# A change to a kernel

A Trainium2 kernel in Tile. Each change is traced through the code before it is run; then its result is given, and at the end why.

## The reference

~~~python
import math
import jax, jax.numpy as jnp
from jax import lax
import numpy as np
D_MODEL = 2048
BATCH = 1
SEQ = 1024
DEPTH = 1
ATT_HEADS = 8
ATT_QK_DIM = 64
ATT_V_DIM = 2 * ATT_QK_DIM
D_ATT = ATT_HEADS * ATT_V_DIM
D_ATT_QK = ATT_HEADS * 2 * ATT_QK_DIM
Q_BLOCK = 128
D_SSM = D_MODEL // 2
SSM_GROUP = 16
SSM_GROUPS = D_SSM // SSM_GROUP
SSM_STATE = 64
DT_MIN = 1e-3
DT_MAX = 1e-1
IN_SIZES = (D_ATT_QK, D_ATT_QK, D_ATT, D_ATT, D_SSM, D_SSM, D_MODEL, D_MODEL)
N_IN = sum(IN_SIZES)
RMS_EPS = 1e-6
kernel_name = "hybrid_diffattn_s5_gated_block"
def rms_norm(x, gain):
    xf = x.astype(jnp.float32)
    y = xf * lax.rsqrt(jnp.mean(xf * xf, axis=-1, keepdims=True) + RMS_EPS)
    return (y * gain.astype(jnp.float32)).astype(x.dtype)
def lambda_init_fn(layer_idx):
    return 0.8 - 0.6 * math.exp(-0.3 * layer_idx)
def diff_attention(q, k, v, lam):
    bsz, seq = q.shape[0], q.shape[1]
    n_blocks = seq // Q_BLOCK
    scale = ATT_QK_DIM ** -0.5
    q_blocks = q.reshape(bsz, n_blocks, Q_BLOCK, ATT_HEADS, 2, ATT_QK_DIM).swapaxes(0, 1)
    k_pos = jnp.arange(seq)
    def one_block(args):
        q_blk, blk = args
        s = jnp.einsum('bqhcd,bkhcd->bhcqk', q_blk, k).astype(jnp.float32) * scale
        q_pos = blk * Q_BLOCK + jnp.arange(Q_BLOCK)
        causal = k_pos[None, :] <= q_pos[:, None]
        s = jnp.where(causal, s, -jnp.inf)
        p = jax.nn.softmax(s, axis=-1)
        w = p[:, :, 0] - lam * p[:, :, 1]
        return jnp.einsum('bhqk,bkhe->bqhe', w.astype(v.dtype), v)
    out = lax.map(one_block, (q_blocks, jnp.arange(n_blocks)))
    return out.swapaxes(0, 1).reshape(bsz, seq, ATT_HEADS, ATT_V_DIM)
def s5_branch(u, lam_re, lam_im, log_dt, b_re, b_im, c_re, c_im, d_skip, w_glu, b_glu):
    f32 = jnp.float32
    bsz, seq, _ = u.shape
    uf = u.astype(f32).reshape(bsz, seq, SSM_GROUPS, SSM_GROUP)
    dt = jnp.exp(log_dt.astype(f32))[:, None]
    lr = lam_re.astype(f32)
    li = lam_im.astype(f32)
    mag = jnp.exp(lr * dt)
    ab_re = mag * jnp.cos(li * dt)
    ab_im = mag * jnp.sin(li * dt)
    nr = ab_re - 1.0
    ni = ab_im
    den = lr * lr + li * li
    coef_re = (nr * lr + ni * li) / den
    coef_im = (ni * lr - nr * li) / den
    br = b_re.astype(f32)
    bi = b_im.astype(f32)
    bb_re = coef_re[..., None] * br - coef_im[..., None] * bi
    bb_im = coef_re[..., None] * bi + coef_im[..., None] * br
    bu_re = jnp.einsum('bsgc,gpc->bsgp', uf, bb_re)
    bu_im = jnp.einsum('bsgc,gpc->bsgp', uf, bb_im)
    a_re = jnp.broadcast_to(ab_re[None, None], (1, seq, SSM_GROUPS, SSM_STATE))
    a_im = jnp.broadcast_to(ab_im[None, None], (1, seq, SSM_GROUPS, SSM_STATE))
    def combine(e1, e2):
        a1r, a1i, b1r, b1i = e1
        a2r, a2i, b2r, b2i = e2
        return (a2r * a1r - a2i * a1i,
                a2r * a1i + a2i * a1r,
                a2r * b1r - a2i * b1i + b2r,
                a2r * b1i + a2i * b1r + b2i)
    _, _, xs_re, xs_im = lax.associative_scan(combine, (a_re, a_im, bu_re, bu_im), axis=1)
    y = (jnp.einsum('bsgp,gcp->bsgc', xs_re, c_re.astype(f32))
         - jnp.einsum('bsgp,gcp->bsgc', xs_im, c_im.astype(f32)))
    y = y.reshape(bsz, seq, D_SSM) + d_skip.astype(f32) * u.astype(f32)
    y = jax.nn.gelu(y.astype(u.dtype))
    return y * jax.nn.sigmoid(y @ w_glu + b_glu)
def setup_inputs(seed: int = 0) -> dict:
    key = jax.random.key(seed)
    ks = jax.random.split(key, 24)
    f32 = jnp.float32
    L = DEPTH
    def nrm(k, shape, std):
        return jax.random.normal(k, shape, f32) * std
    n_idx = jnp.arange(SSM_STATE, dtype=f32)
    lam_re = -0.5 + nrm(ks[10], (L, SSM_GROUPS, SSM_STATE), 0.01)
    lam_im = math.pi * n_idx[None, None, :] + nrm(ks[11], (L, SSM_GROUPS, SSM_STATE), 0.01)
    log_dt = jax.random.uniform(ks[12], (L, SSM_GROUPS), f32,
                                minval=math.log(DT_MIN), maxval=math.log(DT_MAX))
    return {
        "x": jax.random.normal(ks[0], (BATCH, SEQ, D_MODEL), f32),
        "ln_gain": 1.0 + nrm(ks[1], (L, D_MODEL), 0.02),
        "w_in": nrm(ks[2], (L, D_MODEL, N_IN), D_MODEL ** -0.5),
        "q_norm_gain": 1.0 + nrm(ks[3], (L, ATT_QK_DIM), 0.02),
        "k_norm_gain": 1.0 + nrm(ks[4], (L, ATT_QK_DIM), 0.02),
        "lambda_q1": nrm(ks[5], (L, ATT_QK_DIM), 0.1),
        "lambda_k1": nrm(ks[6], (L, ATT_QK_DIM), 0.1),
        "lambda_q2": nrm(ks[7], (L, ATT_QK_DIM), 0.1),
        "lambda_k2": nrm(ks[8], (L, ATT_QK_DIM), 0.1),
        "subln_gain": 1.0 + nrm(ks[9], (L, ATT_V_DIM), 0.02),
        "ssm_lambda_re": lam_re,
        "ssm_lambda_im": lam_im,
        "ssm_log_dt": log_dt,
        "ssm_b_re": nrm(ks[13], (L, SSM_GROUPS, SSM_STATE, SSM_GROUP), (2.0 * SSM_GROUP) ** -0.5),
        "ssm_b_im": nrm(ks[14], (L, SSM_GROUPS, SSM_STATE, SSM_GROUP), (2.0 * SSM_GROUP) ** -0.5),
        "ssm_c_re": nrm(ks[15], (L, SSM_GROUPS, SSM_GROUP, SSM_STATE), (2.0 * SSM_STATE) ** -0.5),
        "ssm_c_im": nrm(ks[16], (L, SSM_GROUPS, SSM_GROUP, SSM_STATE), (2.0 * SSM_STATE) ** -0.5),
        "ssm_d": 1.0 + nrm(ks[17], (L, D_SSM), 0.1),
        "w_glu": nrm(ks[18], (L, D_SSM, D_SSM), D_SSM ** -0.5),
        "b_glu": nrm(ks[19], (L, D_SSM), 0.01),
        "w_proj_att": nrm(ks[20], (L, D_ATT, D_MODEL), D_ATT ** -0.5),
        "w_proj_ssm": nrm(ks[21], (L, D_SSM, D_MODEL), D_SSM ** -0.5),
        "w_out": nrm(ks[22], (L, D_MODEL, D_MODEL), D_MODEL ** -0.5),
    }
def reference(x, ln_gain, w_in, q_norm_gain, k_norm_gain, lambda_q1, lambda_k1, lambda_q2,
              lambda_k2, subln_gain, ssm_lambda_re, ssm_lambda_im, ssm_log_dt, ssm_b_re,
              ssm_b_im, ssm_c_re, ssm_c_im, ssm_d, w_glu, b_glu, w_proj_att, w_proj_ssm, w_out):
    bsz, seq, _ = x.shape
    splits = [int(s) for s in np.cumsum(IN_SIZES)[:-1]]
    for l in range(DEPTH):
        lam_init = lambda_init_fn(l)
        h = rms_norm(x, ln_gain[l])
        proj = h @ w_in[l]
        q, k, v, z_att, u, z_ssm, g_att, g_ssm = jnp.split(proj, splits, axis=-1)
        q = rms_norm(q.reshape(bsz, seq, ATT_HEADS, 2, ATT_QK_DIM), q_norm_gain[l])
        k = rms_norm(k.reshape(bsz, seq, ATT_HEADS, 2, ATT_QK_DIM), k_norm_gain[l])
        v = v.reshape(bsz, seq, ATT_HEADS, ATT_V_DIM)
        lam = (jnp.exp(jnp.sum(lambda_q1[l].astype(jnp.float32) * lambda_k1[l].astype(jnp.float32)))
               - jnp.exp(jnp.sum(lambda_q2[l].astype(jnp.float32) * lambda_k2[l].astype(jnp.float32)))
               + lam_init)
        attn = diff_attention(q, k, v, lam)
        attn = rms_norm(attn, subln_gain[l]) * (1.0 - lam_init)
        y_att = attn.reshape(bsz, seq, D_ATT) * jax.nn.silu(z_att)
        y_ssm = s5_branch(u, ssm_lambda_re[l], ssm_lambda_im[l], ssm_log_dt[l], ssm_b_re[l],
                          ssm_b_im[l], ssm_c_re[l], ssm_c_im[l], ssm_d[l], w_glu[l], b_glu[l])
        y_ssm = y_ssm.astype(x.dtype) * jax.nn.silu(z_ssm)
        merged = (jax.nn.sigmoid(g_att) * (y_att @ w_proj_att[l])
                  + jax.nn.sigmoid(g_ssm) * (y_ssm @ w_proj_ssm[l]))
        x = x + merged @ w_out[l]
    return x
_drawn_inputs = setup_inputs
def setup_inputs(seed=0):
    import zlib
    import numpy as np
    out = dict(_drawn_inputs(seed))
    spreads = {}
    factors = {'ln_gain': 4.846,
     'q_norm_gain': 8.0,
     'k_norm_gain': 8.0,
     'lambda_q1': 200.0,
     'lambda_q2': 3.864,
     'lambda_k2': 5.941,
     'subln_gain': 38.651,
     'ssm_lambda_re': 64.0,
     'ssm_lambda_im': 61.696,
     'ssm_log_dt': 62.12,
     'ssm_b_re': 64.0,
     'ssm_b_im': 64.0,
     'ssm_c_re': 64.0,
     'ssm_c_im': 64.0,
     'ssm_d': 4.386,
     'b_glu': 186.821}
    for name, (base, spread) in spreads.items():
        noise = np.random.default_rng([zlib.crc32(name.encode()), seed]).standard_normal(out[name].shape)
        drawn = base * np.exp(spread * noise) if base else spread * noise
        out[name] = __import__('jax').numpy.asarray(drawn.astype(out[name].dtype))
    for name, factor in factors.items():
        out[name] = (out[name] * factor).astype(out[name].dtype)
    return out
~~~

## The kernel

This version passes the check below. Parts that the changes do not touch are left out, as marked.

~~~python
import itertools
import math
from contextlib import ExitStack
import concourse.bass as bass
import concourse.tile as tile
from concourse import mybir
from concourse._compat import with_exitstack
from concourse.masks import make_identity
F32 = mybir.dt.float32
F32R = mybir.dt.float32r
I32 = mybir.dt.int32
AF = mybir.ActivationFunctionType
ALU = mybir.AluOpType
AX = mybir.AxisListType
PSUM = bass.MemoryType.PSUM
DRAM = bass.MemoryType.DRAM
P = 128
S = 1024
DM = 2048
H = 8
KT = DM // P
NT = S // P
G = 64
CH = 16
NST = 64
TC = 8
NPAIR = G // 2
NP = 1
WT = 512
TAIL = 3
FILL = (10, 9, 10, 9, 10, 9, 10, 9)
KINDS = (("q", 0, 4), ("k", 4, 8), ("v", 8, 12), ("za", 12, 16), ("u", 16, 20), ("zs", 20, 24),
         ("ga", 24, 32), ("gs", 32, 40))
ORDER = (4, 0, 5, 1, 6, 2, 7, 3)
LAG_T = 3.1
LAG_V = 4.5
LAG_S = 0.6
EPS = 1e-6
PACE = 27
WARM = 56
LAM_INIT = 0.8 - 0.6 * math.exp(-0.3 * 0)
NEG = -1.0e30
C_LNG = 0
C_GQ = C_LNG + KT
C_GK = C_GQ + 1
C_SUB = C_GK + 1
C_BGLU = C_SUB + 1
C_LRE = C_BGLU + 8
C_LIM = C_LRE + NPAIR
C_LDT = C_LIM + NPAIR
C_D = C_LDT + NPAIR
N_SMALL = C_D + NPAIR
@with_exitstack
def hybrid_block(ctx: ExitStack, tc: tile.TileContext, x_t, x_n, w_t, w_v, w_glu, w_pa, w_ps,
                 w_out, small, lams, ssm_bc, out):
    nc = tc.nc
    V, A, Q, T, D = nc.vector, nc.scalar, nc.gpsimd, nc.tensor, nc.sync
    def after(ins, other):
        tc.add_manual_dep(ins.ins, other.ins.name,
                          mybir.DependencyInfo(mybir.DependencyClass.Sync, mybir.DependencyReason.DATA),
                          reason="order of loads")
    const = ctx.enter_context(tc.tile_pool(name="const", bufs=1))
    dram = ctx.enter_context(tc.tile_pool(name="dram", bufs=1, space=DRAM))
    wps = []
    def w_s(n, k):
        return w_v[n - 8, k] if 8 <= n < 12 else w_t[n - 4 * (n >= 12), k]
    def split(hi, lo, src, eng=None):
        A.activation(hi, src, AF.Copy)
        (eng or V).tensor_tensor(lo, src, hi.bitcast(F32), ALU.subtract)
    def load_w(src, n, eng=None, pool=None):
        pool, bufs = (wps[0], 2) if pool is None else (pool, 4)
        raw = pool.tile([P, n, WT // n], F32, name="w_raw", tag="w_raw", bufs=bufs)
        D.dma_start(raw, src)
        hi = pool.tile([P, n, WT // n], F32R, name="w_hi", tag="w_hi")
        lo = pool.tile([P, n, WT // n], F32R, name="w_lo", tag="w_lo")
        split(hi, lo, raw, eng)
        return hi, lo
    def newton_rsqrt(pool, y, v, n):
        s = pool.tile(list(v.shape), F32, name=n + "_s", tag=n + "_s", bufs=1)
        yi = y.bitcast(I32)
        V.tensor_scalar(yi, v.bitcast(I32), 1, None, ALU.arith_shift_right)
        V.tensor_scalar(yi, yi, -1.0, float(0x5F3759DF), ALU.mult, ALU.add)
        for _ in range(4):
            V.tensor_tensor(s, y, y, ALU.mult)
            V.tensor_tensor(s, s, v, ALU.mult)
            V.tensor_scalar(s, s, -0.5, 1.5, ALU.mult, ALU.add)
            V.tensor_tensor(y, y, s, ALU.mult)
    def exact_exp(pool, out_, x, n):
        sh = list(x.shape)
        xc = pool.tile(sh, F32, name=n + "xc")
        kf = pool.tile(sh, F32, name=n + "kf")
        r = pool.tile(sh, F32, name=n + "r")
        p = pool.tile(sh, F32, name=n + "p")
        ki = pool.tile(sh, I32, name=n + "ki")
# ... lines 95 to 110 left out
    def exact_sincos(pool, sn, cs, th, n):
        sh = list(th.shape)
        def new(m):
            return pool.tile(sh, F32, name=n + m)
# ... lines 115 to 155 left out
    def cmul(eng, ore, oim, are, aim, bre, bim, t1, t2):
        eng.tensor_tensor(t1, are, bre, ALU.mult)
        eng.tensor_tensor(t2, aim, bim, ALU.mult)
        eng.tensor_tensor(ore, t1, t2, ALU.subtract)
        eng.tensor_tensor(t1, are, bim, ALU.mult)
        eng.tensor_tensor(t2, aim, bre, ALU.mult)
        eng.tensor_tensor(oim, t1, t2, ALU.add)
    sm = const.tile([P, N_SMALL], F32, name="sm")
    ident = const.tile([P, P], F32, name="ident")
    idr = const.tile([P, P], F32R, name="idr")
    maskr = const.tile([P, P], F32R, name="maskr")
    ones2 = const.tile([P, 2], F32, name="ones2")
    sel = const.tile([P, 160], F32R, name="sel")
    gqk = const.tile([P, 1], F32, name="gqk")
    sub8 = const.tile([P, 1], F32, name="sub8")
    nlam = const.tile([P, 1], F32, name="nlam")
    rstd = const.tile([P, NT], F32, name="rstd")
    pad = const.tile([P, 16], F32, name="pad")
    V.memset(pad, 0.0)
    d_k = dram.tile([H, P, S], F32, name="d_k")
    d_qs = [dram.tile([H, P, S], F32, name=f"d_q{i}") for i in range(2)]
    d_ks = [dram.tile([H, P, S], F32, name=f"d_k{i}") for i in range(2)]
    d_vs = [dram.tile([H, P, S], F32, name=f"d_v{i}") for i in range(2)]
    d_x = dram.tile([8, P, S], F32, name="d_x")
    d_u = dram.tile([8, P, S], F32, name="d_u")
    d_p = dram.tile([40, 4, P, 512], F32, name="d_p")
    d_za = dram.tile([H, P, S], F32, name="d_za")
    d_zs = dram.tile([8, P, S], F32, name="d_zs")
    d_ga = dram.tile([KT, P, S], F32, name="d_ga")
    d_gs = dram.tile([KT, P, S], F32, name="d_gs")
    d_yg = dram.tile([8, P, S], F32, name="d_yg")
    d_ys = [dram.tile([8, P, S], F32, name=f"d_ys{i}") for i in range(2)]
    d_ps = dram.tile([KT, P, S], F32, name="d_ps")
    d_o = dram.tile([H, P, S], F32, name="d_o")
    d_row = dram.tile([1, S], F32, name="d_row")
    d_rk = dram.tile([16, S], F32, name="d_rk")
    d_f = dram.tile([H, S], F32, name="d_f")
    d_kz = dram.tile([NPAIR, 32, 256], F32, name="d_kz")
# ... lines 194 to 199 left out
    with tc.tile_pool(name="mk", bufs=1) as mk:
        maskt = mk.tile([P, P], F32, name="maskt")
# ... lines 202 to 209 left out
    def act_half(pool, loader):
        ah = [pool.tile([P, 512], F32R, name="ah", tag=f"ah{k}") for k in range(8)]
        al = [pool.tile([P, 512], F32R, name="al", tag=f"al{k}") for k in range(8)]
        for k in range(8):
            loader(k, ah[k], al[k])
        return ah, al
    def run(steps):
        for _ in steps:
            pass
    def proj_steps(src, a, ps, eng=None, pool=None):
        ah, al = a
        for k in range(8):
            if k % 4 == 0:
                wh, wl = load_w(src[:, k:k + 4], 4, eng, pool)
            for n, (w, b) in enumerate(((wh, ah), (wh, al), (wl, ah))):
                yield T.matmul(ps, lhsT=w[:, k % 4], rhs=b[k], start=(k == 0 and n == 0),
                               stop=(k == 7 and n == 2))
    def bank(pool, tag="pc"):
        return lambda: pool.tile([P, 512], F32, name="pc", tag=tag)
    def ps_tile(t, ct, a, psum, blocks):
        tk = slice(t * 512, (t + 1) * 512)
        ps = psum()
        z = ev.tile([P, 512], F32, name="z", tag="z")
# ... lines 233 to 245 left out
    def branch_weights():
        def blocks():
            for n in range(2 * KT):
                for b in range(2):
                    yield load_w(w_ps[n % KT, :, 4 * b:4 * b + 4], 4, Q if n < 2 * KT - TAIL else V)
        it = blocks()
        queue = [next(it)]
        def take():
            queue.append(next(it, None))
            return queue.pop(0)
        return take
    def finished(src, t):
        def ld(k, hi, lo):
            for d_, s_ in zip((hi, lo), src):
                D.dma_start(d_.bitcast(F32), s_[k, :, t * 512:(t + 1) * 512])
        return ld
    A11, S2, S1, S3, A12, A22, S4 = range(7)
    act = ctx.enter_context(tc.tile_pool(name="act", bufs=1, side="right"))
    with ExitStack() as pa_ctx:
        wp = pa_ctx.enter_context(tc.tile_pool(name="wp", bufs=1, side="right"))
        post = pa_ctx.enter_context(tc.tile_pool(name="post", bufs=1, side="right"))
        hp_ctx = ExitStack()
        hpool = hp_ctx.enter_context(tc.tile_pool(name="hpool", bufs=1))
        acc = pa_ctx.enter_context(tc.tile_pool(name="acc", bufs=4, space=PSUM))
        sps_ctx = ExitStack()
        sps = sps_ctx.enter_context(tc.tile_pool(name="sps", bufs=1, space=PSUM))
        def pair_steps(src, w):
            blocks = []
            for i in range(4):
                raw = wp.tile([P, 512], F32, name="w_raw", tag="w_raw", bufs=5)
# ... lines 276 to 278 left out
            def value(x, y):
                t = wp.tile([P, 512], F32, name="value", tag="value", bufs=2)
                V.tensor_tensor(t, x, y, ALU.add)
                return t
            def parts(i, t):
                hi = wp.tile([P, 512], F32R, name="w_hi", tag=f"w_hi{i}")
                lo = wp.tile([P, 512], F32R, name="w_lo", tag=f"w_lo{i}")
                split(hi, lo, t)
                w[i] = (hi, lo)
# ... lines 288 to 304 left out
        def load_pair(src):
            w = {}
            run(pair_steps(src, w))
            return w
        def prepare(rows):
            for j in range(4):
                a21, a22 = rows[j][:, 512:1024], rows[4 + j][:, 512:1024]
                V.tensor_tensor(a21, a21, a22, ALU.subtract)
        def set_steps(rows, a, steps):
            hs, ls = a
            one, two = slice(0, 512), slice(512, 1024)
            def parts(i, j, x, g=None):
                pool, t = (act, 4 * i + j) if i < 2 else (hpool, f"{i}{j}")
                hi, lo = (pool.tile([P, 512], F32R, name=n, tag=f"{n}{t}") for n in ("ah", "al"))
                hs[i][j], ls[i][j] = hi, lo
                if g is None:
                    split(hi, lo, x)
                else:
                    A.activation(hi, x, AF.Copy, scale=g)
                    V.scalar_tensor_tensor(lo, x, g, hi.bitcast(F32), ALU.mult, ALU.subtract)
# ... lines 325 to 348 left out
        def new_set():
            return [None] * 7, [None] * 7
        def build_set(rows, steps):
            a = new_set()
            run(set_steps(rows, a, steps))
            return a
        def plain_blocks(rows, gain):
            blocks = {}
            for tag, k, t in ((S3, 0, 0), (A12, 0, 1), (A22, 4, 0), (S4, 4, 1)):
                for j in range(k, k + 4):
                    c = slice(t * 512, (t + 1) * 512)
                    D.dma_start(rows[j][:, c], x_t[:, j, c])
                    m = f"{tag}{j % 4}"
                    hi, lo = (hpool.tile([P, 512], F32R, name=y, tag=f"{y}{m}") for y in ("ah", "al"))
                    A.activation(hi, rows[j][:, c], AF.Copy, scale=gain(j))
                    V.scalar_tensor_tensor(lo, rows[j][:, c], gain(j), hi.bitcast(F32), ALU.mult, ALU.subtract)
                    blocks[k // 4, t, j % 4] = hi, lo
                yield blocks
        def plain_pair(n, steps):
            src = w_s(n, 0)
            def weights(i):
                raw = wp.tile([P, 512], F32, name="w_raw", tag="w_raw", bufs=5)
                D.dma_start(raw, src[:, i])
                hi, lo = (wp.tile([P, 512], F32R, name=x, tag=f"{x}{3 + i}") for x in ("w_hi", "w_lo"))
                split(hi, lo, raw)
                return hi, lo
# ... lines 375 to 377 left out
            ps = {o: acc.tile([P, 512], F32, name="acc", tag="acc") for o in ((0, 0), (1, 0), (0, 1), (1, 1))}
            for k, t in ((0, 0), (0, 1), (1, 0), (1, 1)):
# ... lines 380 to 382 left out
                for c in range(2):
                    if t == 0 and c == 1:
                        w[k, 1] = weights(at[k, 1])
                    for j in range(4):
                        hi, lo = blocks[k, t, j]
                        wh, wl = (x[:, j * P:(j + 1) * P] for x in w[k, c])
                        for m, (x, y) in enumerate(((wh, hi), (wh, lo), (wl, hi))):
                            T.matmul(ps[c, t], lhsT=x, rhs=y, start=(k == 0 and j == 0 and m == 0),
                                     stop=(k == 1 and j == 3 and m == 2), skip_group_check=True)
                    if k == 1:
                        st = post.tile([P, 512], F32, name="ps", tag="p1", bufs=2)
                        A.activation(st, ps[c, t], AF.Copy)
                        D.dma_start(d_p[n, out[c, t]], st)
        def gain(k):
            return sm[:, C_LNG + k:C_LNG + k + 1]
        def products(ps, i, a, w, start):
            hs, ls = a
            wh, wl = w[i]
            for j in range(4):
                c = slice(j * P, (j + 1) * P)
                for n, (x, y) in enumerate(((wh, hs), (wh, ls), (wl, hs))):
                    T.matmul(ps, lhsT=x[:, c], rhs=y[i][j], start=(start and j == 0 and n == 0),
                             stop=(j == 3 and n == 2), skip_group_check=True)
        pending = []
        def finish():
            if pending:
                pending.pop()()
        def pair(w, a, out11, out21, out22, out12):
            def bank():
                return acc.tile([P, 512], F32, name="acc", tag="acc")
            pa = bank()
            products(pa, A11, a, w, True)
            p1 = post.tile([P, 512], F32, name="p1", tag="p1", bufs=2)
            A.activation(p1, pa, AF.Copy)
            pb = bank()
            products(pb, S2, a, w, True)
            u2 = post.tile([P, 512], F32, name="u2", tag="u2", bufs=2)
            A.activation(u2, pb, AF.Copy)
# ... lines 421 to 423 left out
            pc = bank()
            products(pc, S1, a, w, True)
            V.tensor_tensor(pc, pc, p1, ALU.subtract)
            products(pb, S3, a, w, False)
            u3 = post.tile([P, 512], F32, name="u3", tag="u3")
            A.activation(u3, pb, AF.Copy)
            out22(pc, u3)
            def rest():
                products(pb, A22, a, w, False)
                out21(pb, p1)
                products(pc, S4, a, w, False)
                out12(pc, u2)
            pending.append(rest)
        def part(n, a, k, w=None):
            def copied(ps):
                st = post.tile([P, 512], F32, name="ps", tag="u3")
                A.activation(st, ps, AF.Copy)
                D.dma_start(d_p[n, 0], st)
            def done(i, op):
                def f(ps, u):
                    V.tensor_tensor(u, ps, u, op)
                    D.dma_start(d_p[n, i], u)
                return f
            pair(w or load_pair(w_s(n, k)), a, copied, done(1, ALU.add), done(2, ALU.subtract),
                 done(3, ALU.subtract))
        def whole(n, a, k, done, qp, rbc=None, w=None):
            at = ((0, 0), (0, 1), (1, 1), (1, 0))
            qs = {}
            if rbc is None:
                for i in range(4):
                    qs[i] = qp.tile([P, 512], F32, name="q", tag="q")
                    D.dma_start(qs[i], d_p[n, i])
            def other(i):
                if i not in qs:
                    c = i // 2
                    q = qp.tile([P, S], F32, name="q", tag="xr", bufs=8)
                    for t in range(2):
                        m = 2 * c + (t if c == 0 else 1 - t)
                        qs[m] = q[:, t * 512:(t + 1) * 512]
                        D.dma_start(qs[m], d_p[n, m])
                    V.tensor_tensor(q, q, rbc, ALU.mult)
                return qs[i]
            e = Q if rbc is None else V
            def first(ps):
                q = other(0)
                V.tensor_tensor(q, ps, q, ALU.add)
                done(*at[0], q)
            def second(ps, u):
                e.tensor_tensor(u, u, other(1), ALU.add)
                V.tensor_tensor(u, ps, u, ALU.add)
                done(*at[1], u)
            def taken(i):
                def f(ps, u):
                    e.tensor_tensor(u, u, other(i), ALU.subtract)
                    V.tensor_tensor(u, ps, u, ALU.subtract)
                    done(*at[i], u)
                return f
            pair(w or load_pair(w_s(n, k)), a, first, second, taken(2), taken(3))
        U = range(16, 20)
        rb_ctx = ExitStack()
        rbc = rb_ctx.enter_context(tc.tile_pool(name="rbp", bufs=1, side="right")).tile([P, S], F32, name="rbc")
        xp = rb_ctx.enter_context(tc.tile_pool(name="xp", bufs=1, side="right"))
        def row(pool=xp):
            return pool.tile([P, S], F32, name="xr", tag="xr", bufs=8)
        warm = sps.tile([P, P], F32, name="warm", tag="v")
# ... lines 489 to 492 left out
        def keep():
            for b in steps:
                blocks.append(b)
                yield b
        plain_pair(16, keep())
        blocks = blocks[0]
        s2 = const.tile([P, 2, NT], F32, name="s2")
        ss = const.tile([P, NT], F32, name="ss")
# ... lines 501 to 509 left out
        rt = sps.tile([NT, P], F32, name="rt", tag="tr", bufs=2)
        T.transpose(rt, rstd, ident)
        rts = const.tile([NT, P], F32, name="rts")
# ... lines 513 to 515 left out
        def normed(k):
            x = row()
            D.dma_start(x, x_t[:, k])
            V.scalar_tensor_tensor(x, x, gain(k), rbc, ALU.mult, ALU.mult)
            return x
# ... lines 521 to 529 left out
        def to_dram(dst):
            def f(n):
                def done(c, t, st):
                    D.dma_start(dst[2 * n + c, :, t * 512:(t + 1) * 512], st)
                return done
            return f
# ... lines 536 to 543 left out
        par = ssm_ctx.enter_context(tc.tile_pool(name="par", bufs=1, side="right"))
        pw = par.tile([P, 2, NPAIR, 9], F32, name="pw")
        coef = par.tile([P, 2, NPAIR], F32, name="coef")
        r8 = par.tile([P, NPAIR], F32, name="r8")
        elo = par.tile([P, 2, NPAIR, 16], F32, name="elo")
        ehi = par.tile([P, 2, NPAIR, 8], F32, name="ehi")
        idc = par.tile([32, CH], F32, name="idc")
        bd = par.tile([P, NP, 2, 32], F32, name="bd")
        sst = par.tile([P, 2, P], F32, name="sst")
        def params():
            with tc.tile_pool(name="pro2", bufs=1, side="right") as pro:
                params_(pro)
        def params_(pro):
            lm = pro.tile([P, 4, 64], F32, name="lm")
            D.dma_start(lm, lams.to_broadcast([P, 4, 64]))
            lp = pro.tile([P, 2, 64], F32, name="lp")
            V.tensor_tensor(lp, lm[:, 0:2], lm[:, 2:4], ALU.mult)
            ls = pro.tile([P, 2], F32, name="ls")
            V.tensor_reduce(ls, lp, AX.X, ALU.add)
            le = pro.tile([P, 2], F32, name="le")
# ... lines 564 to 566 left out
            def new(n):
                return pro.tile([P, NPAIR], F32, name=n)
# ... lines 569 to 581 left out
            pt1 = pro.tile([P, NPAIR, 8], F32, name="pt1")
            pt2 = pro.tile([P, NPAIR, 8], F32, name="pt2")
# ... lines 584 to 631 left out
            zz = pro.tile([P, 1, P], F32, name="zz")
# ... lines 633 to 636 left out
        sp = ssm_ctx.enter_context(tc.tile_pool(name="sp", bufs=1, side="right"))
        ssm = {}
        def ssm_step(i):
            ct, q = divmod(i, 4)
            if q == 0:
                ut = sp.tile([P, S], F32, name="ut", tag="b2")
                D.dma_start(ut, d_u[ct])
                unat = sp.tile([P, 8, TC, CH], F32, name="unat", tag="b1")
                utv = ut.rearrange("p (c j) -> p j c", j=TC)
                for b in range(2):
                    tp = sps.tile([P, 4, P], F32, name="tp", tag="tr", bufs=2)
# ... lines 648 to 652 left out
                ssm["ynat"] = sp.tile([P, TC, 8, CH], F32, name="ynat", tag="b2")
# ... lines 654 to 657 left out
            yt = sp.tile([P, P, TC], F32, name="yt", tag="b1")
            for b in range(2):
                tp = sps.tile([P, 4, P], F32, name="tp", tag="tr", bufs=2)
# ... lines 661 to 664 left out
        def ssm_unit(ct, q, unat, ynat):
            p0 = ct * 4 + q
            pr = slice(p0, p0 + NP)
            tp = sps.tile([P, 2, P], F32, name="tp", tag="tr", bufs=2)
            for g in range(2):
                T.transpose(tp[:, g], unat[:, 2 * q + g].rearrange("p j c -> p (j c)"), ident)
            u = sp.tile([P, 2, P], F32, name="u", bufs=2)
            A.activation(u, tp, AF.Copy)
            bc = sp.tile([P, NP, 4, CH], F32, name="bc", bufs=2)
            D.dma_start(bc, ssm_bc[:, pr])
            bb = sp.tile([P, 2, NP, CH], F32, name="bb", bufs=2)
            s1 = sp.tile([P, NP, 9, CH], F32, name="s1", bufs=2)
            s2 = sp.tile([P, NP, 9, CH], F32, name="s2", bufs=2)
            cf = [coef[:, i, pr].unsqueeze(2).to_broadcast([P, NP, CH]) for i in range(2)]
            cmul(Q, bb[:, 0], bb[:, 1], bc[:, :, 0], bc[:, :, 1], cf[0], cf[1], s1[:, :, 0], s2[:, :, 0])
            bp = sp.tile([P, 2, NP, TC, CH], F32, name="bp", tag="bp", bufs=2)
# ... lines 681 to 683 left out
            ca = sp.tile([P, 2, NP, 9, CH], F32, name="ca", bufs=2)
# ... lines 685 to 693 left out
            cm = sp.tile([P, 2, P], F32, name="cm", bufs=2)
# ... lines 695 to 701 left out
            tp = sps.tile([P, NP, 2, 2, 64], F32, name="tp", tag="tr", bufs=2)
# ... lines 703 to 705 left out
            bm = sp.tile([P, 2, P], F32, name="bm", bufs=2)
            A.activation(bm, tp.rearrange("p r g i n -> p (r g) (i n)"), AF.Copy)
            gp = sps.tile([32, NP, P], F32, name="gp", tag="v")
# ... lines 709 to 712 left out
            gs = sp.tile([32, NP, P], F32, name="gs", tag="f1", bufs=2)
# ... lines 714 to 718 left out
            kr = sp.tile([P, 2, P], F32, name="kr", tag="bp", bufs=2)
# ... lines 720 to 723 left out
            vp = sps.tile([P, NP, 2, P], F32, name="vp", tag="v")
            for g in range(2):
                T.matmul(vp[:, g // 2, g % 2], lhsT=bm[:, g], rhs=u[:, g], start=True, stop=True)
            vs = sp.tile([P, 2, NP, P], F32, name="vs")
# ... lines 728 to 732 left out
            ex = sp.tile([P, 2, NP, 8, 16], F32, name="ex", bufs=2)
            eh = [ehi[:, i, pr].unsqueeze(3).to_broadcast([P, NP, 8, 16]) for i in range(2)]
            el = [elo[:, i, pr].unsqueeze(2).to_broadcast([P, NP, 8, 16]) for i in range(2)]
            e1 = sp.tile([P, NP, 8, 16], F32, name="e1", tag="s1", bufs=2)
            e2 = sp.tile([P, NP, 8, 16], F32, name="e2", tag="s2", bufs=2)
# ... lines 738 to 740 left out
            f1 = sp.tile([P, NP, P], F32, name="f1", tag="f1", bufs=2)
            f2 = sp.tile([P, NP, P], F32, name="f2")
            ro = sp.tile([P, 2, NP, P], F32, name="ro", tag="ro", bufs=2)
# ... lines 744 to 764 left out
            yp = sps.tile([P, NP, 256], F32, name="yp", tag="y")
# ... lines 766 to 773 left out
            w1 = sp.tile([P, 256], F32, name="w1", tag="ro", bufs=2)
# ... lines 775 to 783 left out
        for i, (_, n) in enumerate(order):
            part(n, a, 1)
            while units < min(NPAIR, (i + 1) * NPAIR / PACE):
                ssm_step(units)
                units += 1
                if units == NPAIR:
                    ssm_ctx.close()
                    xp_ctx = ExitStack()
                    xp = xp_ctx.enter_context(tc.tile_pool(name="xp2", bufs=1, side="right"))
                    rows = [row(xp) for _ in range(8)]
                    for k in range(8):
                        D.dma_start(rows[k], d_x[k])
# ... lines 796 to 799 left out
        xp_ctx.close()
        ev_ctx = ExitStack()
        stg = ev_ctx.enter_context(tc.tile_pool(name="stg", bufs=2, side="right"))
        qp = ev_ctx.enter_context(tc.tile_pool(name="qp", bufs=8, side="right"))
        rq = const.tile([P, 16, NT], F32, name="rq")
        nrq = const.tile([P, 16, NT], F32, name="nrq")
        nps = [sps.tile([P, 512], F32, name=f"nps{t}", tag=("v", "y")[t]) for t in range(2)]
        n_norms = [0, 0]
        def qk_norms():
            for t in range(2):
                v = stg.tile([32, 512], F32, name="nv", tag="sq")
                y = stg.tile([32, 512], F32, name="ny", tag="ny", bufs=1)
                V.tensor_scalar(v, nps[t][0:32], 1.0 / 64, EPS, ALU.mult, ALU.add)
                newton_rsqrt(stg, y, v, "nr")
                D.dma_start(d_rk[:, t * 512:(t + 1) * 512], y[16:32])
                yield
                tp = sps.tile([P, 4, 32], F32, name="rqp", tag="tr", bufs=2)
                for j in range(4):
                    T.transpose(tp[:, j], y[:, j * P:(j + 1) * P], ident[0:32, 0:32])
                V.tensor_copy(rq[:, :, 4 * t:4 * t + 4].rearrange("p a t -> p t a"), tp[:, :, 0:16])
            V.tensor_scalar(nrq, rq, -1.0, None, ALU.mult)
        def norms(src, row, t):
            sq = stg.tile([P, 512], F32, name="sq", tag="sq")
            A.activation(sq, src, AF.Square)
            hi, lo = split_tiles()
            split(hi, lo, sq)
            for n, m in enumerate((hi, lo)):
                T.matmul(nps[t], lhsT=sel[:, 32 - row:160 - row], rhs=m,
                         start=(n_norms[t] == 0), stop=(n_norms[t] == 31), skip_group_check=True)
                n_norms[t] += 1
        def store2(dst, hi, lo):
            for d_, s_ in zip(dst, (hi, lo)):
                D.dma_start(d_, s_.bitcast(F32))
        def split_tiles():
            return (stg.tile([P, 512], F32R, name="sh_", tag="sh_"),
                    stg.tile([P, 512], F32R, name="sl_", tag="sl_", bufs=1))
        def evac_q(h, t, st):
            tk = slice(t * 512, (t + 1) * 512)
            hi, lo = split_tiles()
            A.activation(hi, st, AF.Copy, scale=gqk)
            V.scalar_tensor_tensor(lo, st, gqk, hi.bitcast(F32), ALU.mult, ALU.subtract)
            store2([d[h, :, tk] for d in d_qs], hi, lo)
            norms(st, 2 * h, t)
        def evac_k(h, t, st):
            D.dma_start(d_k[h, :, t * 512:(t + 1) * 512], st)
            norms(st, 16 + 2 * h, t)
        def norms_k():
            def load(n):
                h, t = divmod(n, 2)
                st = stg.tile([P, 512], F32, name="ks", tag="ks", bufs=1)
                D.dma_start(st, d_k[h, :, t * 512:(t + 1) * 512])
                rb = stg.tile([P, 512], F32, name="rb", tag="rb", bufs=1)
                for c in range(2):
                    D.dma_start(rb[64 * c:64 * c + 64],
                                d_rk[2 * h + c:2 * h + c + 1, t * 512:(t + 1) * 512].to_broadcast([64, 512]))
                return st, rb
            ahead = load(0)
            for n in range(16):
                yield
                h, t = divmod(n, 2)
                st, rb = ahead
                V.tensor_tensor(st, st, rb, ALU.mult)
                hi, lo = split_tiles()
                split(hi, lo, st)
                store2([d[h, :, t * 512:(t + 1) * 512] for d in d_ks], hi, lo)
                if n < 15:
                    ahead = load(n + 1)
        def evac_v(h, t, st):
            tp = sps.tile([P, 512], F32, name="vt", tag="tr", bufs=2)
            for j in range(4):
                T.transpose(tp[:, j * P:(j + 1) * P], st[:, j * P:(j + 1) * P], ident)
            hi, lo = split_tiles()
            split(hi, lo, tp)
            store2([d[h, :, t * 512:(t + 1) * 512] for d in d_vs], hi, lo)
        def evac_gate(dst, silu):
            def f(i, t, st):
                if silu:
                    sg = stg.tile([P, 512], F32, name="sg", tag="sq")
                    A.activation(sg, st, AF.Sigmoid)
                    Q.tensor_tensor(st, st, sg, ALU.mult)
                else:
                    A.activation(st, st, AF.Sigmoid)
                D.dma_start(dst[i, :, t * 512:(t + 1) * 512], st)
            return f
        evacs = {"q": evac_q, "k": evac_k, "v": evac_v, "za": evac_gate(d_za, True), "zs": evac_gate(d_zs, True),
                 "ga": evac_gate(d_ga, False), "gs": evac_gate(d_gs, False)}
        first = {kind: i for kind, i, _ in KINDS}
        for i, (kind, n) in enumerate(order):
            f, m = evacs[kind], n - first[kind]
            whole(n, a, 0, lambda c, t, st, f=f, m=m: f(2 * m + c, t, st), qp, None, w)
            w = None
            if n == 8:
                steps = qk_norms()
            if n in (8, 10, 12):
                next(steps, None)
            if i == 12:
                ks = norms_k()
            if i >= 12:
                next(ks, None)
        finish()
        ev_ctx.close()
# ... lines 901 to 903 left out
        def head_steps(h):
            n = itertools.count()
            def load(dst, src):
                ins = D.dma_start(dst.bitcast(F32), src)
                i = next(n)
                if h:
                    after(ins, marks[(h - 1) * NT + 1 + i // 2])
            qs, kh, kl, vs = tiles = [], [], [], []
            for c in range(2):
                rows = slice(64 * c, 64 * c + 64)
                q_, k1, k2 = (kq.tile([P, S], F32R, name=n, tag=f"{n}{c}") for n in ("qs", "kh", "kl"))
                for e in range(2):
                    for x, d_ in ((q_, d_qs[e]), (k1, d_ks[0]), (k2, d_ks[1])):
                        load(x[64 * e:64 * e + 64], d_[h, rows])
                        yield tiles
                qs.append(q_)
                kh.append(k1)
                kl.append(k2)
            for n_, d_ in zip(("vh", "vl"), d_vs):
                vs.append(kq.tile([P, NT, P], F32R, name=n_, tag=n_))
                load(vs[-1], d_[h].rearrange("p (t c) -> p t c", c=P))
                yield tiles
        def load_head(h):
            return list(head_steps(h))[-1]
        wps.append(ctx.enter_context(tc.tile_pool(name="wpool", bufs=3)))
        ev = ctx.enter_context(tc.tile_pool(name="ev", bufs=2))
        kq_ctx = ctx.enter_context(ExitStack())
        kq = kq_ctx.enter_context(tc.tile_pool(name="kq", bufs=2))
        gl_ctx = ExitStack()
        gl = gl_ctx.enter_context(tc.tile_pool(name="gl", bufs=3))
        heads = {}
        def first_head():
            for heads[0] in head_steps(0):
                yield
        head0 = first_head()
        def yg_inputs(t):
            def ld(k, hi, lo):
                r = wp.tile([P, 512], F32, name="ya", tag="value", bufs=2)
                D.dma_start(r, d_yg[k, :, t * 512:(t + 1) * 512])
                split(hi, lo, r)
            return ld
        for t in range(2):
            tk = slice(t * 512, (t + 1) * 512)
            ya = act_half(act, yg_inputs(t))
            for ct in range(8):
# ... lines 949 to 951 left out
                for b in range(2):
                    raw = wp.tile([P, 4, P], F32, name="w_raw", tag="w_raw", bufs=5)
                    D.dma_start(raw, w_glu[ct, :, 4 * b:4 * b + 4])
                    m = (2 * ct + b) % 7
                    hi, lo = (wp.tile([P, 4, P], F32R, name=n, tag=f"{n}{m}") for n in ("w_hi", "w_lo"))
                    split(hi, lo, raw)
                    ws.append((hi, lo))
                r = gl.tile([P, 512], F32, name="r", tag="r")
                D.dma_start(r, d_yg[ct, :, tk])
                z = gl.tile([P, 512], F32, name="z", tag="z")
                D.dma_start(z, d_zs[ct, :, tk])
                Q.tensor_tensor(r, r, z, ALU.mult)
                ps = acc.tile([P, 512], F32, name="pg", tag="acc")
# ... lines 965 to 968 left out
                sg = gl.tile([P, 512], F32, name="sg", tag="sg", bufs=2)
                A.activation(sg, ps, AF.Sigmoid, bias=sm[:, C_BGLU + ct:C_BGLU + ct + 1])
                V.tensor_tensor(r, r, sg, ALU.mult)
                hi, lo = (gl.tile([P, 512], F32R, name=n, tag=n, bufs=2) for n in ("yh", "yl"))
# ... lines 973 to 979 left out
    ac2 = ctx.enter_context(tc.tile_pool(name="ac2", bufs=1, space=PSUM, side="right"))
    sums = const.tile([P, H, NT, 2], F32, name="sums")
    ssq = const.tile([P, H, NT], F32, name="ssq")
    with ExitStack() as at:
        at.enter_context(kq_ctx.pop_all())
        pex = at.enter_context(tc.tile_pool(name="pex", bufs=2))
        wtp = at.enter_context(tc.tile_pool(name="wtp", bufs=1))
        osp = at.enter_context(tc.tile_pool(name="osp", bufs=2))
        tiny = at.enter_context(tc.tile_pool(name="tiny", bufs=6))
        ssp = at.enter_context(tc.tile_pool(name="ssp", bufs=2, space=PSUM))
        tps = at.enter_context(tc.tile_pool(name="tps", bufs=1, space=PSUM))
        def weights(i, h, tt, ld):
            qs, kh, kl, _ = ld
            w = (tt + 1) * P
            pc = [pex.tile([P, S], F32, name="pe", tag=f"pe{c}", bufs=4 if c == 0 else 2) for c in range(2)]
            su = tiny.tile([P, 2], F32, name="su", tag="su")
            mx = tiny.tile([P, 2], F32, name="mx", tag="mx")
            if w <= 512:
                both = ssp.tile([P, 2, 512], F32, name="s2", tag="s")
                sc = [both[:, 0], both[:, 1]]
            else:
                sc = [ssp.tile([P, S], F32, name="s", tag="s") for _ in range(2)]
# ... lines 1002 to 1018 left out
            rr = tiny.tile([P, 1], F32, name="rr", tag="rr")
# ... lines 1020 to 1022 left out
        def transpose_w(tt, w, wt):
            t = tt % 4
            for j0 in range(0, tt + 1, 4):
                n = min(4, tt + 1 - j0)
                tp = tps.tile([P, 4, P], F32, name="tp", tag="tp", bufs=2)
                for j in range(n):
                    T.transpose(tp[:, j], w[:, (j0 + j) * P:(j0 + j + 1) * P], ident)
                split(wt[0][:, j0:j0 + n, t * P:(t + 1) * P], wt[1][:, j0:j0 + n, t * P:(t + 1) * P],
                      tp[:, 0:n])
        def values(h, qb, wt, ld):
# ... lines 1033 to 1035 left out
            op = tps.tile([P, 512], F32, name="op", tag="op")
# ... lines 1037 to 1043 left out
            os_ = osp.tile([P, 512], F32, name="os", tag="os")
            A.activation(os_, op, AF.Copy, scale=sub8)
            za = osp.tile([P, 512], F32, name="oz", tag="oz", bufs=1)
            D.dma_start(za, d_za[h, :, tk])
            sq = osp.tile([P, 512], F32, name="osq", tag="osq", bufs=1)
# ... lines 1049 to 1052 left out
        def sums_of(h, qb, sq):
            sm_ = tps.tile([P, 4, 2], F32, name="osm", tag="op")
            for t in range(4):
                T.matmul(sm_[:, t], lhsT=sq[:, t * P:(t + 1) * P], rhs=ones2, start=True, stop=True)
            V.tensor_copy(ssq[:, h, 4 * qb:4 * qb + 4], sm_[:, :, 0])
        late = []
        def put(i, f):
            late.append((i, f))
            late.sort(key=lambda a: a[0])
        def drain(i):
            while late and late[0][0] <= i:
                late.pop(0)[1]()
        def filler():
            psa0 = act_half(act, finished(d_ys, 0))
            for ct in range(KT):
                yield from ps_tile(0, ct, psa0, bank(ac2), ps_weights)
            psa.append(act_half(act, finished(d_ys, 1)))
            for ct in range(KT - TAIL):
                yield from ps_tile(1, ct, psa[0], bank(ssp, "s") if ended and ct % 2 else bank(ac2), ps_weights)
# ... lines 1072 to 1074 left out
        def feed(n):
            owed[0] += n
            while owed[0] > 0:
                owed[0] -= 1
                if next(fill, 0):
                    return
        with tc.manual_schedule(engines={T.engine}):
            for h in range(H):
                ld = heads.get(h) or load_head(h)
                wts = [[wtp.tile([P, 4 * qb + 4, 512], F32R, name=n, tag=f"{n}{qb}") for n in ("wth", "wtl")]
# ... lines 1085 to 1092 left out
                        def vals(i=i, h=h, qb=qb, wt=wts[qb], ld=ld):
                            sq = values(h, qb, wt, ld)
                            put(i + LAG_V + LAG_S, lambda: sums_of(h, qb, sq))
# ... lines 1096 to 1107 left out
        fr = tiny.tile([P, H, NT], F32, name="fr", tag="fr", bufs=1)
# ... lines 1109 to 1114 left out
        fp = tps.tile([64, P], F32, name="fp", tag="tp", bufs=2)
        T.transpose(fp, fr.rearrange("p h t -> p (h t)"), ident)
        fs = tiny.tile([64, P], F32, name="fs", tag="fs", bufs=1)
        V.tensor_copy(fs, fp)
        D.dma_start(d_f.rearrange("h (t p) -> (h t) p", p=P), fs)
    prp = ctx.enter_context(tc.tile_pool(name="prp", bufs=2))
    mg = ctx.enter_context(tc.tile_pool(name="mg", bufs=1))
    po = ctx.enter_context(tc.tile_pool(name="po", bufs=5, space=PSUM))
    ac3 = ctx.enter_context(tc.tile_pool(name="ac3", bufs=2, space=PSUM))
    wp2 = ctx.enter_context(tc.tile_pool(name="wp2", bufs=4))
    def pa_inputs(t, pool):
        tk = slice(t * 512, (t + 1) * 512)
        late = []
        def ld(k, hi, lo):
            r = prp.tile([P, 512], F32, name="pr", tag="pr", bufs=4)
            D.dma_start(r, d_o[k, :, tk])
            f = prp.tile([P, 512], F32, name="pf", tag="pf", bufs=3)
            D.dma_start(f, d_f[k:k + 1, tk].to_broadcast([P, 512]))
            V.tensor_tensor(r, r, f, ALU.mult)
            late.append((hi, lo, r))
            if k:
                split(*late[k - 1])
            if k == 7:
                split(*late[k])
# ... lines 1139 to 1143 left out
    for t in range(2):
        tk = slice(t * 512, (t + 1) * 512)
        mh, ml = [], []
        for ct in range(KT):
            ps = ac3.tile([P, 512], F32, name="pc", tag="pc")
            mark = list(proj_steps(w_pa[ct], halves[t], ps, None, wp2))[0]
            z = ev.tile([P, 512], F32, name="z", tag="z")
            D.dma_start(z, d_ga[ct, :, tk])
            r = prp.tile([P, 512], F32, name="r", tag="r")
# ... lines 1153 to 1155 left out
            mh.append(mg.tile([P, 512], F32R, name="mh", tag=f"mh{ct}"))
            ml.append(mg.tile([P, 512], F32R, name="ml", tag=f"ml{ct}"))
            split(mh[ct], ml[ct], r)
        for cb in range(4):
            ps = [po.tile([P, 512], F32, name="o", tag="o") for _ in range(4)]
# ... lines 1161 to 1167 left out
            for i in range(4):
                tt = slice((4 * t + i) * P, (4 * t + i + 1) * P)
                r = prp.tile([P, 512], F32, name="x", tag="x", bufs=4)
# ... lines 1171 to 1175 left out
    def rep(a):
        return np.concatenate([a, a], axis=0)
# ... lines 1178 to 1182 left out
    def tiles(m):
        k, n = m.shape
        return m.reshape(k // P, P, n // P, P).transpose(2, 1, 0, 3)
    def wide(m):
        k, n = m.shape
        return m.reshape(k // P, P, n // 512, 512).transpose(2, 1, 0, 3)
    def blocks(m):
        k, n = m.shape
        m = m.reshape(k // 1024, 2, 4, P, n // 256, 2, P)[:, :, :, :, :, ::-1]
        return m.transpose(4, 0, 3, 1, 5, 2, 6).reshape(n // 256, k // 1024, P, 4, 512)
# ... lines 1193 to 1198 left out
    def pairs(a):
        a = a.reshape((NPAIR, 2, NST) + a.shape[2:])
        a = np.moveaxis(a, 0, 2)
        return a.reshape((P,) + a.shape[2:])
# ... lines 1203 to 1215 left out
_INS = ["x_t", "x_n", "w_t", "w_v", "w_glu", "w_pa", "w_ps", "w_out", "small", "lams", "ssm_bc"]
def kernel(**inputs):
# ... lines 1218 to 1223 left out
    for name in _INS:
        a = _np.ascontiguousarray(laid[name])
        arrays[f"in_{name}_dram"] = a
        args.append(nc.dram_tensor(f"in_{name}_dram", a.shape, mybir.dt.from_np(a.dtype), kind="ExternalInput").ap())
    args.append(nc.dram_tensor("out_0_dram", (S, DM), F32, kind="ExternalOutput").ap())
# ... lines 1229 to 1233 left out
~~~

## The check

Each version is built for the chip and then run in the instruction-level simulator with its race detector on. The run must end, and the outputs must be finite and agree with the reference within bounds. A version can fail by a data race, a semaphore race, a deadlock, NaN or inf, wrong values, a read of memory that it has not written, or a refusal by the build. The simulator fills memory that was never written with NaN and refuses most reads of bytes that still belong to an earlier tile. Tile gives a tile its slot at its first write; tiles of one tag take their slots in the order in which the code first writes them, while other ready work may be reordered; a deadlock over slots is found when the kernel is built.

## Change 1, to the kernel above

~~~diff
--- before.py
+++ after.py
@@ -395,7 +395,11 @@
                         D.dma_start(d_p[n, out[c, t]], st)
         def gain(k):
             return sm[:, C_LNG + k:C_LNG + k + 1]
+        tick, postponed = [0], []
         def products(ps, i, a, w, start):
+            tick[0] += 1
+            while postponed and postponed[0][0] <= tick[0]:
+                postponed.pop(0)[1]()
             hs, ls = a
             wh, wl = w[i]
             for j in range(4):
@@ -403,7 +407,7 @@
                 for n, (x, y) in enumerate(((wh, hs), (wh, ls), (wl, hs))):
                     T.matmul(ps, lhsT=x[:, c], rhs=y[i][j], start=(start and j == 0 and n == 0),
                              stop=(j == 3 and n == 2), skip_group_check=True)
-        pending = []
+        pending, turn, more = [], [0], []
         def finish():
             if pending:
                 pending.pop()()
@@ -425,7 +429,11 @@
             products(pc, S1, a, w, True)
             V.tensor_tensor(pc, pc, p1, ALU.subtract)
             products(pb, S3, a, w, False)
-            u3 = post.tile([P, 512], F32, name="u3", tag="u3")
+            turn[0] ^= 1
+            if more and turn[0]:
+                u3 = more[0].tile([P, 512], F32, name="u3", tag="u3", bufs=1)
+            else:
+                u3 = post.tile([P, 512], F32, name="u3", tag="u3")
             A.activation(u3, pb, AF.Copy)
             out22(pc, u3)
             def rest():
@@ -800,7 +808,8 @@
         xp_ctx.close()
         ev_ctx = ExitStack()
         stg = ev_ctx.enter_context(tc.tile_pool(name="stg", bufs=2, side="right"))
-        qp = ev_ctx.enter_context(tc.tile_pool(name="qp", bufs=8, side="right"))
+        more.append(stg)
+        qp = ev_ctx.enter_context(tc.tile_pool(name="qp", bufs=5, side="right"))
         rq = const.tile([P, 16, NT], F32, name="rq")
         nrq = const.tile([P, 16, NT], F32, name="nrq")
         nps = [sps.tile([P, 512], F32, name=f"nps{t}", tag=("v", "y")[t]) for t in range(2)]
@@ -808,7 +817,7 @@
         def qk_norms():
             for t in range(2):
                 v = stg.tile([32, 512], F32, name="nv", tag="sq")
-                y = stg.tile([32, 512], F32, name="ny", tag="ny", bufs=1)
+                y = stg.tile([32, 512], F32, name="ny", tag="rb", bufs=1)
                 V.tensor_scalar(v, nps[t][0:32], 1.0 / 64, EPS, ALU.mult, ALU.add)
                 newton_rsqrt(stg, y, v, "nr")
                 D.dma_start(d_rk[:, t * 512:(t + 1) * 512], y[16:32])
@@ -821,12 +830,14 @@
         def norms(src, row, t):
             sq = stg.tile([P, 512], F32, name="sq", tag="sq")
             A.activation(sq, src, AF.Square)
-            hi, lo = split_tiles()
+            hi, lo = (stg.tile([P, 512], F32R, name=n, tag=n) for n in ("nh", "nl"))
             split(hi, lo, sq)
-            for n, m in enumerate((hi, lo)):
-                T.matmul(nps[t], lhsT=sel[:, 32 - row:160 - row], rhs=m,
-                         start=(n_norms[t] == 0), stop=(n_norms[t] == 31), skip_group_check=True)
-                n_norms[t] += 1
+            def add():
+                for m in (hi, lo):
+                    T.matmul(nps[t], lhsT=sel[:, 32 - row:160 - row], rhs=m,
+                             start=(n_norms[t] == 0), stop=(n_norms[t] == 31), skip_group_check=True)
+                    n_norms[t] += 1
+            postponed.append((tick[0] + 3, add))
         def store2(dst, hi, lo):
             for d_, s_ in zip(dst, (hi, lo)):
                 D.dma_start(d_, s_.bitcast(F32))
@@ -888,15 +899,16 @@
             f, m = evacs[kind], n - first[kind]
             whole(n, a, 0, lambda c, t, st, f=f, m=m: f(2 * m + c, t, st), qp, None, w)
             w = None
-            if n == 8:
+            if n == 9:
                 steps = qk_norms()
-            if n in (8, 10, 12):
+            if n in (9, 11, 13):
                 next(steps, None)
-            if i == 12:
+            if i == 20:
                 ks = norms_k()
-            if i >= 12:
+            if i >= 20:
                 next(ks, None)
         finish()
+        run(ks)
         ev_ctx.close()
         hp_ctx.close()
         sps_ctx.close()
~~~

### Trace

1. The hunks, in order.
 - `products` gains a counter `tick` and a list `postponed`. Due closures run before that call's matmuls.
 - `pair` alternates `u3` between `post` and, once `more` holds a pool, `more[0]` with tag "u3", `bufs=1`.
 - `more.append(stg)`; `qp` goes from 8 to 5 buffers.
 - `y` in `qk_norms` moves from tag "ny" to tag "rb", both with one buffer.
 - `norms` takes new tags "nh" and "nl" (two buffers each) instead of `split_tiles()`. Its two matmuls into `nps[t]` are postponed by three ticks.
 - `qk_norms` advances at n = 9, 11, 13 instead of 8, 10, 12. `norms_k` starts at i == 20 instead of 12, and `run(ks)` follows `finish()`.

2. Ticks of one `whole`. `pair` calls `products` for A11, S2, A12, S1 and S3. The pending `rest` of the pair before adds A22 and S4, which makes seven ticks a pair. Where `finish()` and `out11` stand lies in left-out lines of `pair`. Both fall between S2 and S1, as `pc = bank()` comes after them. So A11 is 1, S2 is 2, A22 and S4 of the older pair are 3 and 4, A12 is 5, S1 is 6, S3 is 7. The four `done` calls come at ticks 3 to 5 (three of them) and 7.

3. Do all norm matmuls precede the read of `nps`? The last k pair is n = 7. Its final `done` comes after S4 inside `whole(8)`, at tick 4, due at tick 7, which is S3 of `whole(8)`. After `whole(8)` the sum would lack no terms. The new code makes `steps = qk_norms()` and its first `next` after `whole(9)`, so every closure has been traced by then. The read after `whole(9)` closes this question.

4. `start` and `stop` of the group. `n_norms[t]` is read and raised inside `add`, when the matmul is really issued. Per t there are 8 q rows and 8 k rows, with hi and lo: 32 matmuls, indices 0 to 31. The list runs from the front with non-decreasing due ticks, so the first gets `start` and index 31 gets `stop`. `nps[t]` is `[P, 512]` F32, 2048 bytes, one whole bank, and the Trainium skill's PSUM page says that a `first_mm` clears written bits only in the bank that holds the output. Interleaving with the `acc` banks therefore disturbs no sum. `hi`, `lo`, `row` and `t` belong to each call of `norms`, so the closures do not share variables.

5. "nh" and "nl" with two slots: can a third norm be written before the first one's matmul is traced? Yes. With dones at ticks 3, 4 and 5, due ticks are 6, 7 and 8, so the third `split` is traced at tick 5 while the first matmul comes at the head of tick 6. The third tile then waits for the release of the first, which depends on that later matmul. Is it a cycle? The first matmul needs only its own hi and lo, sel, and the earlier writes of `nps`. The PE work before it is products through tick 5, none of which needs the third norm. If `out11` stands after `finish()` and A12, due ticks are 6, 7 and 8, and S1 comes after the first matmul. S1 needs `pc`, whose slot comes free through the evacuation of an older bank; that op is traced before the norm. The subtraction `V.tensor_tensor(pc, pc, p1, ...)` may queue behind the blocked lo, but the postponed matmul does not need it. No cycle.

6. The fourth norm (tick 7) needs the second's slot. That matmul is due at tick 7, and drains before that call's own products. "sq" with two slots: the third `sq` may be held meanwhile, but nothing before the releasing matmul asks for the next `sq`. This closes too.

7. `qp` with five slots. Pair n loads q0 to q3. Its q1 and q3 are read in `rest`, inside pair n+1, and pair n+1 loads its own four at its start. q0(n+1) takes the fifth slot; q0(n) and q2(n) come free at the dones inside pair n, which serve q1(n+1) and q2(n+1). q3(n+1) must await `rest(n)`. Does `rest(n)` need q3(n+1)? It uses q1(n), q3(n), p1 and u2 of pair n, and the same weights and activations as pair n.

8. The harder form of that question: the load of q3(n+1) is written before `load_pair` for pair n+1 on the same queue, and A11 and S2 of pair n+1 come before `rest(n)` on PE. Kept strictly in code order, this would close a ring. Between these loads only tiles of one tag keep their first-write order; the weight loads carry tag "w_raw", are ready, and may go ahead of a load that has no slot. A11 and S2 then run, `rest(n)` runs, and q3(n+1) gets its slot; its first reader is `rest(n+1)`. If slots go round in turn instead, q2(n+1) waits for q1(n), and `out22` of pair n+1 comes after `finish()`. Still open-ended, no ring, though it rests on that reordering.

9. `u3` in two pools. It is written by `A.activation(u3, pb, AF.Copy)` and consumed by `out22`, never by `rest`. `norms` squares `st` at once, so no postponed matmul reads `u3`. The `stg` tile's next use is two pairs later, and the last reader is inside `whole`, before `ev_ctx.close()`. Its ops are on SBUF, so Q may read it.

10. Tag "rb" shared by `y` and `rb`. `y` of t = 1 waits for the transposes of t = 0, traced just before it at n = 11. The transposes of t = 1 are traced at n = 13. `order` is assigned in left-out lines; where positions equal n for these small n, `load(0)` at i = 20 comes later and takes the slot after them. Both halves of `d_rk` are written from n = 9 and n = 11, before i = 20.

11. `norms_k` trips. The first `next` at i = 20 does `load(0)` and stops before trip 0. With 36 entries in `order`, i = 20 to 35 gives 16 calls, ending at the yield of trip 15. `run(ks)` does trip 15, before `ev_ctx.close()` and before `head_steps` reads `d_ks`. No key half is lost.

12. Space on the right side: nh and nl add four tiles of 2 KiB per partition, u3 one; `qp` gives back three, "ny" one. Net growth is 2 KiB. The whole total cannot be formed from printed lines.

13. Weighing. No read precedes its write, and the accumulation is complete before it is read. The riskiest change is the five-slot `qp` around `rest`, closed by q3(n+1) having no reader before `rest(n+1)` and by weight loads under another tag. What remains is the unseen 2 KiB and that scheduling. The forecast is a pass.

Verdict before the run: it passes the check (chance of passing: 77 in 100).

### Result

The version passed the check. It also gave the right result on a Trainium2 chip.

## Why change 1 passed

A near version produced NaN or inf:

~~~text
NonfiniteError: d_k0_75 has 32768 nan elements, 50%
~~~

From that version to this one:

~~~diff
--- before.py
+++ after.py
@@ -909,4 +909,5 @@
                 next(ks, None)
         finish()
+        run(ks)
         ev_ctx.close()
         hp_ctx.close()
~~~

The likeliest break is the key normalisation. `norms_k` loads block 0 and yields before trip 0, so finishing its 16 trips takes 17 resumptions. The kernel before began at `if i == 12:`. `KINDS` spans 40 column pairs, and 36 remain without the four of `U`; `order` itself is not printed. Positions 12 to 35 then gave 24 resumptions. The change starts at `if i == 20:`, and positions 20 to 35 give 16. The sixteenth does trip 14 and stops at the yield of trip 15, which is head 7, columns 512 to 1023.

The added `run(ks)` does that trip, before `ev_ctx.close()` and before `head_steps` reads `d_ks`. The near version lacks only this line. Its message fits: `load(x[64 * e:64 * e + 64], d_[h, rows])` reads 64 × 1024 = 65536 elements, and 32768, exactly 50%, were NaN, one unwritten 64 × 512 half. The name `d_k0_75` points to `d_ks[0]`, tile `d_k0`; that the head is 7 is likely, as the message names none. The deciding rule comes from the code's generator count, and from the check's NaN fill of unwritten memory.

The later accumulation also holds: the last postponed norm matmul is due at the last `products` of pair 8, and the first `next(steps, None)`, after `whole` of pair 9, reads `nps` after it (`if n == 9:` itself only makes the generator).

The trace in hindsight. The forecast was right. Step 11 decided it: 16 calls end at the yield of trip 15, and `run(ks)` does that trip; the near run confirms it. Step 13 ranked the five-slot `qp` as riskiest and did not mention this line. Recounted: seven ticks a pair, 32 matmuls per `t`, net 2 KiB. Steps 2 and 5 rest on where `finish()` and `out11` stand in left-out lines of `pair`; step 11 takes 36 entries for the unprinted `order`; step 8 rests on weight loads going ahead of the held load. The pass settles, for the checker, the space doubt of step 12 and the slot deadlock doubts of steps 5 and 8. The right result on the chip was reported separately.

To carry over. When a change starts a generator later in a loop, count its resumptions, including the one spent before the first trip, against its trips, and find the line that runs the remainder before the first reader of its output.
